# A change to a kernel

A Trainium2 kernel in raw Bass. Each change is traced through the code before it is run; then its result is given, and at the end why.

## The inputs

From the reference program:

~~~python
D_MODEL = 1024
BATCH = 1
SEQ = 512
DEPTH = 1
HEAD_DIM = 64
NSA_HEADS = 8
NSA_KV_HEADS = 2
NSA_REP = NSA_HEADS // NSA_KV_HEADS
CMP_LEN = 32
CMP_STRIDE = 16
CMP_HIDDEN = 256
SLC_LEN = 64
SLC_COUNT = 16
WINDOW = 512
DSA_HEADS = 8
KV_LATENT = 128
IDX_HEADS = 8
IDX_DIM = 64
IDX_TOPK_MAX = 256
N_HEADS_TOTAL = NSA_HEADS + DSA_HEADS
MIX_WIDTH = N_HEADS_TOTAL * HEAD_DIM
N_BUCKETS = 32
BUCKET_EXACT = 16
BUCKET_MAX_DIST = 128
N_EXPERTS = 32
TOP_K = 4
D_EXPERT = D_MODEL
SWIGLU_LIMIT = 7.0
SWIGLU_ALPHA = 1.702
MOE_BLOCK = 128
Q_BLOCK = 128
SLC_Q_BLOCK = 32
FORCE_SCORE = 1e4
LN_EPS = 1e-5
RMS_EPS = 1e-6
DEEPNORM_ALPHA = (2 * DEPTH) ** 0.25
DEEPNORM_BETA = (8 * DEPTH) ** -0.25
IN_COLS = sum(IN_SPLITS)
kernel_name = 'hybrid_nsa_dsa_moe_deepnorm_block'
~~~

The reference program's inputs, by name, type and shape:

~~~text
x: float32 [1, 512, 1024]
c: float32 [1, 1024]
w_ada: float32 [1, 1024, 6144]
b_ada: float32 [1, 6144]
w_in: float32 [1, 1024, 2528]
cmp_k_pos: float32 [1, 32, 64]
cmp_k_w1: float32 [1, 2048, 256]
cmp_k_w2: float32 [1, 256, 64]
cmp_v_pos: float32 [1, 32, 64]
cmp_v_w1: float32 [1, 2048, 256]
cmp_v_w2: float32 [1, 256, 64]
ckv_gain: float32 [1, 128]
kidx_gain: float32 [1, 64]
kidx_bias: float32 [1, 64]
w_uk: float32 [1, 8, 128, 64]
w_uv: float32 [1, 8, 128, 64]
nsa_out_gain: float32 [1, 512]
dsa_out_gain: float32 [1, 512]
rel_bias: float32 [32, 16]
w_out: float32 [1, 1024, 1024]
ln1_gain: float32 [1, 1024]
ln1_bias: float32 [1, 1024]
w_router: float32 [1, 1024, 32]
b_router: float32 [1, 32]
w_gate: float32 [1, 32, 1024, 1024]
b_gate: float32 [1, 32, 1024]
w_up: float32 [1, 32, 1024, 1024]
b_up: float32 [1, 32, 1024]
w_down: float32 [1, 32, 1024, 1024]
b_down: float32 [1, 32, 1024]
ln2_gain: float32 [1, 1024]
ln2_bias: float32 [1, 1024]
~~~

## The kernel

This version passes the check below. Parts that the changes do not touch are left out, as marked.

~~~python
import math
from contextlib import ExitStack
import concourse.bass as bass
import numpy as np
from concourse import mybir
T = 512
D = 1024
P = 128
QT = T // P
KC = D // P
DH = 64
NH = 8
# ... lines 13 to 39 left out
GT = 32
NX = 128
NXL = NX + 4
# ... lines 43 to 45 left out
FIRST_A, FIRST_B = 0, 1
# ... lines 47 to 49 left out
def build_layer(nc, a, out):
    f32, bf16, i32, u32 = mybir.dt.float32, mybir.dt.bfloat16, mybir.dt.int32, mybir.dt.uint32
    ALU, ACT, AX = mybir.AluOpType, mybir.ActivationFunctionType, mybir.AxisListType
    ds = bass.ds
    ctx = ExitStack()
    with ctx:
        def sb(name, shape, dt=f32):
            return ctx.enter_context(nc.sbuf_tensor(name, shape, dt))
        def sem(name):
            return ctx.enter_context(nc.semaphore(name))
        arena = sb("arena", [P, 48, D])
        ring = arena[:, 0:24, :]
        att = arena[:, 24:40, :].rearrange("p a b -> p (a b)")
        hT = arena[:, 40:44, :].rearrange("p a (c t) -> p (a c) t", t=T)
        pa = arena[:, 44:48, :].rearrange("p a b -> p (a b)")
        ringf = ring[:, :, :].rearrange("p a b -> p (a b)")
        hTf = hT[:, :, :].rearrange("p a b -> p (a b)")
        w_in = ringf[:, 0:KC * IN_COLS].rearrange("p (k n) -> p k n", k=KC)
        ada1 = att[:, :].rearrange("p (k n) -> p k n", k=KC)
        def part(first, *shape):
# ... lines 70 to 72 left out
            v = att[:, first:first + n]
# ... lines 74 to 121 left out
        wis = small[:, 204:236].rearrange("p (q n) -> p q n", q=QT)
        st = small[:, 236:260].rearrange("p (q n) -> p q n", q=QT)
        mv = small[:, 260:268].rearrange("p (q n) -> p q n", q=QT)
        ss4, rs4, rk4 = small[:, 268:272], small[:, 272:276], small[:, 276:280]
        usum, umin = small[:, 280:376], small[:, 376:472]
        rsum = small[:, 472:568]
        max8 = small[:, 568:576]
        cnt, need = small[:, 576:577], small[:, 577:578]
        kin = work.rearrange("p (q n) -> p q n", q=QT)
        w2 = ringf[:, 20224:20480].rearrange("p (s f d) -> p s f d", s=2, f=2)
        wukv = ringf[:, 20480:21504].rearrange("p (s h d) -> p s h d", s=2, h=NH)
        sel_s = ringf[:, 21504:23040].rearrange("p (q t) -> p q t", q=3)
        E_sb = ringf[0:16, 21504:21504 + EW]
        selm = ringf[:, 23040:23808].bitcast(bf16).rearrange("p (q t) -> p q t", q=3)
        ada_bias = ringf[:, 20480:21504].rearrange("p (u n) -> p u n", u=4)
        rst, msq, rtmp = small[:, 580:584], small[:, 584:588], small[:, 588:592]
        ones = ringf[:, 24096:24224]
        cone = ringf[:, 24320:24576].bitcast(bf16)
        banks = ctx.enter_context(nc.psum_tensor("banks", [P, 8, 512], f32))
        bank = [banks[:, n, :] for n in range(8)]
        YB = [(bank[m], bank[n]) for m, n in ((7, 0), (1, 2), (3, 4), (1, 2))]
        XB = [(bank[m], bank[n]) for m, n in ((4, 5), (6, 7), (2, 3), (4, 5))]
        e_d = nc.dram_tensor("bias_by_distance", (16, EW), f32).ap()
        w_out = ringf[:, 8192:16384].rearrange("p (k n) -> p k n", k=KC)
        ada_ring = [ringf[:, n * 4096:(n + 1) * 4096].rearrange("p (k n) -> p k n", k=KC) for n in range(4)]
        ada_half = ada_ring + ada_ring
        rows = [att[:, n * D:(n + 1) * D] for n in (0, 1, 2, 3, 6)]
        g1r, sc2r, sh2r, ln1g, ln1b = rows[0:5]
        ln2g, ln2b = arena[:, 24, :], arena[:, 25, :]
        x1 = xn
        yt = ringf[:, 16384:18432].rearrange("p (u n) -> p u n", u=2)
        h2 = ringf[:, 18432:20480].rearrange("p (u n) -> p u n", u=2)
        h2T = [v.rearrange("p (k t) -> p k t", k=KC) for v in (ringf[:, 20480:21504], hTf[:, 0:1024], hTf[:, 1024:2048], ringf[:, 20480:21504])]
        ada_part = ringf[:, 22016:22784].rearrange("p (u n) -> p u n", u=3)
        w_rt = ringf[:, 23808:24064].rearrange("p (k e) -> p k e", k=KC)
        b_rt = ringf[:, 24064:24096]
        ms = master[:, :, :].rearrange("p a b -> p (a b)")
        cb = cbias[:, :, :].rearrange("p a b -> p (a b)")
        TG = cb[:, 0:198].bitcast(bf16).rearrange("p (q e n) -> p q e n", q=QT, n=3)
        posr = cb[:, 200:332].rearrange("p (q n) -> p q n", q=QT)
        moe_cst = cb[:, 332:365]
        iota4 = moe_cst[:, M_IOTA:M_IOTA + GT].unsqueeze(1).to_broadcast([P, 4, GT])
        TGk = cb[:, 365:377].bitcast(bf16).rearrange("p (q n) -> p q n", q=QT)
        ends_i = cb[:, 445:448].bitcast(i32)
        slot_tok, backv, warm = cb[:, 409:410], cb[:, 410:411], cb[:, 411:412]
        land_i, item_i = ([ms[:, 400 * v + c:400 * v + c + w].bitcast(i32) for v in range(2)] for c, w in ((0, NX + 2), (136, NXL)))
        perm_i, done_i, done7_i, base_i = ([ms[:, 400 * v + c:400 * v + c + NE].bitcast(i32) for v in range(2)] for c in (272, 304, 336, 368))
        G2 = cst[:, 256:512]
        lnst = misc[:, 768:816].rearrange("p (q n) -> p q n", q=QT)
        lnmv = misc[:, 816:824].rearrange("p (q n) -> p q n", q=QT)
        lnr = misc[:, 824:832].rearrange("p (n q) -> p n q", q=QT)
        val = misc[:, 832:840].rearrange("p (n v) -> p n v", v=2)
        held = misc[:, 840:846].rearrange("p (n v) -> p n v", v=2)
        idx_g, idx_s = misc[:, 846:847].bitcast(u32), misc[:, 847:848].bitcast(u32)
        lg, sel, eq4, cum4, ex4 = (ringf[:, 21504 + 128 * n:21632 + 128 * n].rearrange("p (q e) -> p q e", q=QT) for n in range(5))
        fresh = ringf[:, 23568:23696].rearrange("p (q e) -> p q e", q=QT)
        selb = ringf[:, 22144:22208].bitcast(bf16).rearrange("p (q e) -> p q e", q=QT)
        m8 = ringf[:, 22208:22240].rearrange("p (q n) -> p q n", q=QT)
        rsm = ringf[:, 22240:22272].rearrange("p (n q) -> p n q", q=QT)
        tc = ringf[0:NE, 22272:22272 + M_W - M_TIE]
        tie, thr = tc[:, 0:33], tc[:, M_THR - M_TIE:M_THR - M_TIE + 16]
        kth, parity = tc[:, M_K - M_TIE:M_K - M_TIE + NX], tc[:, M_PAR - M_TIE:M_PAR - M_TIE + NX]
        ecol = tc[:, M_E - M_TIE:M_E - M_TIE + 1]
        steps = ringf[0:NE, 22592:23120].rearrange("p (e k) -> p e k", k=16)
        n33, key = ringf[0:NE, 23120:23153], ringf[0:NE, 23160:23193]
        tA, tB, tC = (ringf[0:NE, 23200 + 32 * n:23232 + 32 * n] for n in range(3))
        ccol = [ringf[0:NE, 23296 + n:23297 + n] for n in range(24)]
        other_row, curve = (ringf[0:NE, 22592 + 64 * n:22624 + 64 * n] for n in range(2))
        gap_row, chosen_row, square_row, rises = (cst[0:NE, 512 + NE * n:544 + NE * n] for n in range(4))
        nearest, taken = misc[0:NE, 800:801], misc[0:NE, 801:802]
        second2, rest2, size2, place2, before2, start2, ending2, order2, start1, moved = (misc[0:NE, 802 + n:803 + n] for n in range(10))
        kth7, parity7 = (banks[0:NE, 7, 128 * n:128 * n + 128] for n in range(2))
        iota7 = banks[:, 7, 352:480]
        place7, part7, ident7 = (banks[0:NE, 7, 256 + NE * n:288 + NE * n] for n in range(3))
        size_row = cb[0:NE, 413:445]
        starts2 = misc[0:NE, 768:800]
        items2 = identb[0:NE, :]
        loads2, diag2 = (cb[0:NE, 377 + 16 * n:393 + 16 * n].bitcast(bf16) for n in range(2))
        cols2, one2 = cb[0:NE, 198:200].bitcast(bf16), cb[0:NE, 412:413].bitcast(bf16)
        trib = identb
        gcl = cst[:, 0:256]
        sig, ucl = (bank[n][:, 0:256] for n in (5, 6))
        yb, xg = (misc[:, 256 * n:256 * n + 256] for n in range(2))
        hTe = misc[:, 512:768].rearrange("p (k t) -> p k t", k=KC)
# ... lines 206 to 213 stand in the diff
        ft = ringf[:, 4096:8192].rearrange("p (q n) -> p q n", q=QT)
        ada_d = nc.dram_tensor("conditioning", (3, D), f32).ap()
        h2_d = nc.dram_tensor("moe_input", (4 * T, D // 4), f32).ap()
        acc_d = nc.dram_tensor("moe_output", (4 * T, D // 4), f32).ap()
        h2_rows = h2_d.rearrange("(t j) n -> t (j n)", j=4)
        acc_rows = acc_d.rearrange("(t j) n -> t (j n)", j=4)
        bias_d = nc.dram_tensor("expert_bias", (4 * NE, 768), f32).ap()
        bias_rows_d = bias_d.rearrange("(e j) n -> e j n", j=4)
        loads = {}
        def loaded(name):
            if name not in loads:
                loads[name] = sem("ld_" + name)
            return loads[name]
        chain_s = {k: sem("own_" + k) for k in ("dve", "act", "pool")}
        s_bias = sem("bias_table_ready")
        s_bias_sb = sem("bias_table_in_sbuf")
        s_silu = sem("silu_ready")
        s_xT = sem("xT_ready")
        s_ada = sem("ada_ready")
        s_adaT = sem("ada_columns_ready")
        s_hT = sem("hT_ready")
        s_proj = sem("proj_done")
        s_pev = [sem("proj_evac_dve"), sem("proj_evac_act")]
        s_nat = sem("norms_ready")
        s_sqrt = sem("sqrt_done")
# ... lines 239 to 253 left out
        s_relu = sem("relu_ready")
        s_isc = sem("index_score_used")
        s_S = sem("logits_done")
        s_ttr = sem("biased_ready")
        s_exp = sem("exp_ready")
        s_nrm = sem("probs_ready")
        s_T = sem("probs_transposed")
        s_Tev = sem("probsT_in_sbuf")
        s_PV = sem("pv_done")
        s_O, s_oev, s_sq = sem("pair_done"), sem("pair_in_sbuf"), sem("squares_ready")
        s_ss, s_rt, s_mix = sem("squares_summed"), sem("inverse_roots_ready"), sem("mix_ready")
        s_rb = sem("inverse_roots_spread")
        s_sel = sem("selection_ready")
        s_gT, s_gTev = sem("gelu_transposed"), sem("geluT_in_sbuf")
        s_cS, s_cSub, s_cExp, s_cN = sem("cmp_logits"), sem("cmp_shifted"), sem("cmp_exp"), sem("cmp_probs")
        s_cT, s_cTev = sem("cmp_T"), sem("cmp_T_in_sbuf")
        s_hTa, s_gsig, s_tab, s_idb = sem("hT_ready_act"), sem("gates_ready"), sem("table_row_ready"), sem("square_bf16_ready")
        s_quart, s_qev = sem("ada_quarters_done"), sem("ada_quarters_in_sbuf")
        s_y, s_yrd = sem("w_out_done"), sem("y_used")
        s_lv, s_lr, s_xh, s_h2, s_h2st = sem("ln_var"), sem("ln_root"), sem("xhat_ready"), sem("h2_ready"), [sem(f"h2_stored{n}") for n in range(2)]
        s_ab, s_x1 = sem("ln_rows_ready"), sem("x1_ready")
        s_rT, s_rTev, s_rl, s_rex, s_rnm = sem("h2_transposed"), sem("h2T_in_sbuf"), sem("router_logits"), sem("router_exp"), sem("router_max")
        s_selb, s_pos, s_tables = sem("selected_ready"), sem("positions_done"), sem("tables_ready")
        s_rows2, s_pos2 = sem("table_rows_ready"), sem("table_products_done")
        s_below = sem("rows_below_down_units_free")
# ... lines 279 to 285 stand in the diff
        s_gu, s_dn = sem("gate_up_slot_used"), sem("down_slot_used")
        s_oh, s_rtm, s_idx = sem("one_hot_ready"), sem("slots_done"), sem("slot_indices_ready")
        s_val, s_ws, s_ix = sem("slot_values_in_turn"), sem("slot_values_moved_on"), sem("scatter_indices_ready")
        s_g, s_sc = sem("gathered"), sem("scattered")
        s_xe = sem("rows_transposed")
        s_a, s_gdr, s_sig, s_urd = sem("gate_up_done"), sem("gate_read"), sem("sigmoid_ready"), sem("up_read")
        s_pr, s_act = sem("gated_ready"), sem("activations_ready")
        s_at, s_c, s_yb = sem("activations_transposed"), sem("down_done"), sem("y_weighted")
        s_al = [sem(f"moe_output{q}_loaded") for q in range(QT)]
        s_fo, s_out = sem("final_ready"), sem("stored")
        s_past, s_dpast = sem("pool_past_waits"), sem("dve_past_waits")
        proj = [(False, q, nat[:, q, :]) for q in range(QT)]
        proj += [(True, QI + P * j, qiT[:, j, :]) for j in range(4)]
        proj += [(True, KCC, kcT), (True, VCC, vcT), (True, KSC, ksT), (True, KWC, kwT)]
        proj += [(True, QN + P * j, qnT[:, j, :]) for j in range(4)]
        proj += [(True, QD + P * j, qdT[:, j, :]) for j in range(4)]
        NPJ = len(proj)
        def w_in_part(col):
            return 0 if col >= NAT else 1 if col >= QI else 4 if col >= QD else 2 if col >= KCC else 3
        def last_step(p):
            return 8 * p + 7 if p < 4 else 4 * p + 19
        def bias_rows(p):
            return (p, p + 4) if p < 4 else (2 * p, 2 * p + 1)
        def half_of(h):
            return slice(h * DH, (h + 1) * DH)
        def index_bank(n):
            return 4 if n % 2 == (n >= 8) else 6
        def pj_scale(i):
            return -0.125 if (i >= 12) else None
        def pj_wait(eng, i):
            if i < 8:
                eng.wait_ge(s_pev[i % 2], i // 2 + 1)
            else:
                eng.wait_ge(s_pev[1], i - 3)
        blocks = ExitStack()
        block = blocks.enter_context(nc.Block())
        @block.sync
        def _(sp):
            def load(name, dst, src):
                sp.dma_start(dst, src).then_inc(loaded(name), 16)
            def row_load(n, src):
                dst = rows[n] if n < 5 else arena[:, 19 + n, :]
                load("rows", dst, src.to_broadcast([P, D]))
            def ada_load(n):
                c0 = (2, 2, 4, 4, 3, 3, 5, 5)[n] * D + (n % 2) * 512
                load(f"ada{n // 2}", ada_half[n], a["w_ada"][0, :, c0:c0 + 512].rearrange("(k p) n -> p k n", p=P))
            load("cst", cst[:, :], a["k_cst"])
            load("tab", onehot, a["k_onehot"])
            load("tab", tab[0:N_BUCKETS, :], a["rel_bias"])
            with nc.allow_non_contiguous_dma(reason="small vectors with features on partitions"):
                load("bada", cT, a["c"].rearrange("b (k p) -> p (b k)", p=P))
                load("bada", badaT, a["b_ada"][:, 0:2 * D].rearrange("b (k p) -> p (b k)", p=P))
            load("x0", xn[:, 0, :], a["x"][0, 0:P, :])
            for part2 in range(4):
                load(f"ada{part2}", ada1[:, 2 * part2:2 * part2 + 2, :],
                     a["w_ada"][0, part2 * 256:(part2 + 1) * 256, 0:2 * D].rearrange("(k p) n -> p k n", p=P))
            for n, (src, dst, w) in enumerate(W_IN_MOVES):
                if n == 4:
                    load("x", xn[:, 1:QT, :], a["x"][0, P:T, :].rearrange("(q p) n -> p q n", p=P))
                load(f"w_in{w_in_part(dst)}", w_in[:, :, dst:dst + w],
                     a["w_in"][0, :, src:src + w].rearrange("(k p) n -> p k n", p=P))
            with nc.allow_non_contiguous_dma(reason="small vectors with features on partitions"):
                for s, n in enumerate(("cmp_k_pos", "cmp_v_pos")):
                    load("small", pos2[:, s, :], a[n][0].rearrange("(l p2) d -> (p2 d) l", p2=2))
                load("small", ckvg, a["ckv_gain"].rearrange("a p -> p a"))
                for half in range(2):
                    hs = slice(half * DH, (half + 1) * DH)
                    load("small", kig[hs], a["kidx_gain"].rearrange("a p -> p a"))
                    load("small", kib[hs], a["kidx_bias"].rearrange("a p -> p a"))
                for g in range(NG):
# ... lines 356 to 379 left out
            for s, src in enumerate((kcT, vcT)):
                for g in range(NG):
                    for lp in range(2):
                        sp.dma_start(X[lp * DH:(lp + 1) * DH, s, g, 0:T - 1],
                                     src[g * DH:(g + 1) * DH, lp:T - 1 + lp]).then_inc(s_X, 16)
            sp.wait_ge(s_proj, 12)
            for m in range(2):
                load("w1", w1[1][:, :, m, :], a["cmp_v_w1"][0].rearrange("(k m p) f -> p m k f", m=2, p=P)[:, m])
            sp.wait_ge(s_proj, NPJ)
            sp.wait_ge(s_cmp, 1)
            for n in range(4):
                ada_load(n)
            for n, c in enumerate((2, 4, 3, 5)):
                for j in range(4):
                    c0 = c * D + 256 * j
                    load("ada_bias", ada_bias[32 * j:32 * j + 32, n, :], a["b_ada"][:, c0:c0 + 256].to_broadcast([32, 256]))
            sp.wait_ge(s_sel, 3)
            load("w_rt", w_rt, a["w_router"][0].rearrange("(k p) n -> p k n", p=P))
            load("w_rt", b_rt, a["b_router"].to_broadcast([P, NE]))
            masters_after(0)
            sp.wait_ge(s_quart, 2)
            ada_load(4)
            ada_load(5)
            masters_after(1)
            sp.wait_ge(s_quart, 3)
            ada_load(6)
            ada_load(7)
# ... lines 407 to 418 stand in the diff
                sp.dma_start(arena[:, rows2, :], src).then_inc(s_wd[q] if ready is None else ready, 16)
            def bias_load(sem_, c0, c1, e, b):
                dst = brow[1:P:GT, b, c0:c1]
                if type(b) is not int:
                    dst = dst.rearrange("p a n -> p (a n)")
# ... lines 424 to 432 stand in the diff
            load("w_out", w_out[:, 4:8, :], a["w_out"][0, 512:1024, :].rearrange("(k p) n -> p k n", p=P))
            masters_after(3)
            sp.wait_ge(s_qev, 4)
            load("ada_d", ada_d.rearrange("u (j n) -> j u n", j=4), ada_part[0:P:32, :, :])
            sp.wait_ge(s_O, 4)
            for n, name in enumerate(("b_gate", "b_up", "b_down")):
                load("b_exp", bias_d[:, 256 * n:256 * n + 256], a[name][0].rearrange("e (j n) -> (e j) n", j=4))
            sp.wait_ge(loaded("ada_d"), 16)
            for n in range(3):
                row_load(n, ada_d[n:n + 1, :])
            row_load(3, a["ln1_gain"])
            row_load(4, a["ln1_bias"])
            masters_after(4)
            masters_after(5)
            sp.wait_ge(s_T, NS)
            load("x", x1, a["x"].rearrange("b (q p) n -> p (b q) n", p=P))
# ... lines 449 to 461 stand in the diff
                sp.wait_ge(s_x1, q + 1)
                sp.dma_start(acc_rows[q * P:(q + 1) * P, :], x1[:, q, :]).then_inc(s_zst, 16)
            rows_out(0)
            rows_out(1)
            rows_out(2)
            sp.wait_ge(s_idb, 2)
            load("cst", moe_cst, a["k_moe"][:, 0:M_TIE])
# ... lines 469 to 483 stand in the diff
            bias_load(s_bd, 512, 768, eB, 1)
            for n in range(2):
                sp.wait_ge(s_h2st[n], 32)
            sp.wait_ge(s_rT, QT)
            for q in (0, 1):
                down_load(q, eA, 0)
            for q in (0, 1):
                down_load(q, eB, 24, s_wdb)
            sp.wait_ge(s_zst, 16 * QT)
            for q in (2, 3):
                down_load(q, eB, 24, s_wdb)
            sp.wait_ge(s_below, 1)
            for q in (2, 3):
                down_load(q, eA, 0)
            sp.wait_ge(s_wdb, 64)
            for q in range(4):
                sp.wait_ge(s_wd[q], 16)
                sp.sem_inc(s_wd[q], 16)
            sp.wait_ge(s_tables, 1)
            n_items = sp.value_load(ends_i[0:1, 0:1], min_val=NE, max_val=NX)
# ... lines 504 to 523 stand in the diff
                for q in range(4):
                    if q == 3:
                        sp.wait_ge(s_c, done + 1)
                    elif q:
                        sp.wait_ge(s_dn, done * 3 + q)
                    sp.wait_ge(s_wd[q], x * 16)
                    down_load(q, e, first)
            with sp.Fori(2, CHOSEN_FIRST + 2) as x:
                reload(x, 0)
            sp.wait_ge(s_tables, 2)
            with sp.Fori(CHOSEN_FIRST + 2, NE) as x:
                reload(x, 1)
            sp.wait_ge(s_gu, n_items * 7)
            row_load(5, a["ln2_gain"])
            row_load(6, a["ln2_bias"])
            sp.wait_ge(s_sc, n_items * 16 + 32)
            for q in range(QT):
                sp.dma_start(acc[:, q, :], acc_rows[q * P:(q + 1) * P, :]).then_inc(s_al[q], 16)
            for q in range(QT):
                sp.wait_ge(s_fo, q + 1)
                sp.dma_start(out[0, q * P:(q + 1) * P, :], ft[:, q, :]).then_inc(s_out, 16)
            sp.wait_ge(s_out, 16 * QT)
        @block.gpsimd
        def _(pool):
            pool.wait_ge(loaded("cst"), 16)
# ... lines 549 to 564 left out
            def link(ins):
                own[0] += 1
                ins.then_inc(chain_s["pool"], 1)
                pool.wait_ge(chain_s["pool"], own[0])
            def squares(p):
                pool.wait_ge(s_oev, p + 1)
                n, first = p // 4, p % 4 == 0
                own_sq = sqs[n] if first else sq[:, 2 * n + 1, :]
                if first:
# ... lines 574 to 587 left out
            pool.wait_ge(loaded("rows"), 80)
# ... lines 589 to 606 left out
            def gather(ready, free):
                pool.wait_ge(s_idx, ready)
                if free is not None:
# ... lines 610 to 618 left out
            def scatter(moved, weighted, landed):
                pool.wait_ge(s_ix, moved)
                pool.wait_ge(s_yb, weighted)
                pool.wait_ge(s_sc, landed)
# ... lines 623 to 637 left out
            n_items = pool.value_load(ends_i[0:1, 0:1], min_val=NE, max_val=NX)
# ... lines 639 to 646 left out
        def _(pe):
# ... lines 648 to 658 left out
            def x_transposes(q):
                for k in range(KC):
# ... lines 661 to 665 left out
            for k in range(KC):
                if k % 2 == 0:
                    pe.wait_ge(loaded(f"ada{k // 2}"), 16)
                for c in range(4):
                    last = nc.tensor.matmul(bank[7][32 * c:32 * c + 32, :], siluc[:, k:k + 1].to_broadcast([P, 32]),
                                            ada1[:, k, c * 512:(c + 1) * 512], start=(k == 0), stop=(k == KC - 1))
# ... lines 672 to 745 left out
            for i, (tr, where, _dst) in enumerate(proj):
# ... lines 747 to 762 left out
                for k in range(KC):
                    if not tr:
                        last = nc.tensor.matmul(b[:, 0:NATW], hT[:, k, where * P:(where + 1) * P],
                                                w_in[:, k, NAT:NAT + NATW], start=(k == 0), stop=(k == KC - 1))
                        continue
                    last = nc.tensor.matmul(b[:, :], w_in[:, k, where:where + P], hT[:, k, :], start=(k == 0), stop=(k == KC - 1))
# ... lines 769 to 779 left out
            def quarters_part(i, m):
# ... lines 781 to 783 left out
                for k in (2 * m, 2 * m + 1):
                    for j in range(4):
                        last = nc.tensor.matmul(bank[7][32 * j:32 * j + 32, 0:256], siluc[:, k:k + 1].to_broadcast([P, 32]),
                                                ada_half[2 * i + j // 2][:, k, (j % 2) * 256:(j % 2 + 1) * 256],
                                                start=(k == 0), stop=(k == KC - 1))
# ... lines 789 to 810 left out
            def mixed(q, n, k0, k1):
                for k in range(k0, k1):
                    pe.wait_ge(s_mix, k + 1 if k >= 4 else 4)
                    last = nc.tensor.matmul(YB[q][n][:, :], mixT[:, k, q * P:(q + 1) * P], w_out[:, k, n * 512:(n + 1) * 512],
                                            start=(k == 0), stop=(k == KC - 1))
                if k1 == KC:
# ... lines 817 to 836 left out
            def logits(s):
# ... lines 838 to 840 left out
                if s == 32 and masked is False:
# ... lines 842 to 864 left out
            def outputs(s):
# ... lines 866 to 882 left out
                if p < 4 and s == last_step(p):
                    pe.wait_ge(s_cTev, 2)
                    rows32 = slice(CP * p, CP * p + CP)
# ... lines 886 to 905 left out
            for n in range(2):
                mixed(0, n, 4, KC)
            mixed(1, 1, 0, 4)
            for n in range(2):
                mixed(1, n, 4, KC)
            def router_transposes(q):
# ... lines 912 to 915 left out
                for k in range(KC):
                    last = nc.tensor.transpose(bank[b + k // 4][:, (k % 4) * P:(k % 4 + 1) * P], h2[:, q % 2, k * P:(k + 1) * P], ident)
                last.then_inc(s_rT, 1)
            def router_logits(q):
                pe.wait_ge(s_rTev, 2 * q + 2)
                for k in range(KC):
                    last = nc.tensor.matmul(bank[7 if q < 3 else 0][:, q * NE:(q + 1) * NE], h2T[q][:, k, :], w_rt[:, k, :], start=(k == 0), stop=(k == KC - 1))
                last.then_inc(s_rl, 1)
            for n in range(2):
                mixed(2, n, 0, KC)
            pe.wait_ge(s_yrd, 2)
            mixed(3, 0, 0, KC)
# ... lines 928 to 930 left out
            mixed(3, 1, 0, KC)
# ... lines 932 to 945 left out
                                     start=(q2 == 0), stop=(q2 == q))
            for q in range(QT):
                nc.tensor.matmul(bank[6][0:NE, 0:NE], cone[:, 0:NE], selb[:, q, :], start=(q == 0), stop=(q == QT - 1))
            for q in range(QT):
                last = nc.tensor.matmul(bank[6][0:NE, NE:NE + 1], selb[:, q, :], cone[:, 0:1], start=(q == 0), stop=(q == QT - 1))
            last.then_inc(s_pos, 1)
            for n in range(4):
                last = nc.tensor.matmul(bank[n][:, :], cone[:, 0:P], cone[:, :], start=True, stop=True)
            last.then_inc(s_open, 1)
            def slots():
                for q in range(QT):
                    last = nc.tensor.matmul(bank[4][:, 0:6], OH[:, q, :], TGk[:, q, :], start=(q == 0), stop=(q == QT - 1))
                last.then_inc(s_rtm, 1)
            pe.wait_ge(s_selb, 3)
            for q in range(QT):
                last = nc.tensor.matmul(bank[4][:, 0:3], OH[:, q, :], TGk[:, q, 0:3], start=(q == 0), stop=(q == QT - 1))
            last.then_inc(s_pos, 1)
            pe.wait_ge(s_oh, 1)
            for q in range(QT):
                last = nc.tensor.matmul(bank[4][:, 3:6], OH[:, q, :], TGk[:, q, 3:6], start=(q == 0), stop=(q == QT - 1))
            last.then_inc(s_rtm, 1)
            def strip(j):
                return slice(GT * j, GT * j + GT)
            def quarter(j):
                return slice(256 * j, 256 * j + 256)
# ... lines 971 to 980 stand in the diff
                pe.wait_ge(s_wd[q], landed)
                for c in range(2):
                    for j in range(4):
                        last = nc.tensor.matmul(bank[2 * b + 1][strip(j), 0:256], actT[:, q, c, :], DN(b, q, c)[:, quarter(j)],
                                                start=False, stop=(q == 3 and c == 1), skip_group_check=True)
                last.then_inc(s_c if q == 3 else s_dn, 1)
            def down_begins(b, landed, ready):
                pe.wait_ge(s_at, ready)
                pe.wait_ge(s_db, ready)
                for q in (0, 1):
                    down(b, q, landed)
            pe.sem_inc(s_gu, 6)
            pe.sem_inc(s_dn, 2)
            pe.wait_ge(s_oh, 2)
            pe.wait_ge(s_idx, 1)
            slots()
            pe.wait_ge(loaded("cst"), 48)
            pe.wait_ge(s_gb, 1)
            pe.wait_ge(s_xe, 1)
            for k in range(KC):
                gate_up(0, k, 64 if k >= 4 else 32)
            def land(m, v):
                return pe.value_load(land_i[v][0:1, ds(m, 1)], min_val=0, max_val=NE - 1)
            def table_products(v):
                pe.wait_ge(s_rows2, v + 1)
# ... lines 1006 to 1015 left out
            def gate_up_begins(b, m, at):
                pe.wait_ge(s_gb, m + 1)
                pe.wait_ge(s_xe, m + 1)
                for k in range(6):
                    gate_up(b, k, at * 32 + 32)
            def second_half(b, m, at, at1):
                down_begins(1 - b, at1 * 16 + 16, m)
                for k in (6, 7):
                    gate_up(b, k, at * 32 + 32)
# ... lines 1025 to 1040 left out
            n_items = pe.value_load(ends_i[0:1, 0:1], min_val=NE, max_val=NX)
            n_pairs = pe.value_load(ends_i[0:1, 1:2], min_val=NE // 2, max_val=NX // 2)
# ... lines 1043 to 1069 left out
        def _(act):
# ... lines 1071 to 1075 left out
            for q in range(QT):
                act.wait_ge(s_xT, q + 1)
                for k in range(4, KC):
                    nc.scalar.activation(hT[:, k, q * P:(q + 1) * P], XB[q][1][:, (k - 4) * P:(k - 3) * P], ACT.Identity, bias=adaT[:, k:k + 1],
                                         scale=adaT[:, 8 + k:9 + k]).then_inc(s_hTa, 1)
            def projected(i):
                act.wait_ge(s_proj, i + 1)
                dst = proj[i][2]
                src = bank[i % 4][:, 0:dst.shape[-1]]
                sc = pj_scale(i)
                nc.scalar.activation(dst, src, ACT.Copy, scale=1.0 if sc is None else sc).then_inc(s_pev[1], 1)
# ... lines 1087 to 1195 left out
            n_items = act.value_load(ends_i[0:1, 0:1], min_val=NE, max_val=NX)
# ... lines 1197 to 1201 left out
            def link(ins):
                own[0] += 1
                ins.then_inc(chain_s["act"], 1)
                act.wait_ge(chain_s["act"], own[0])
# ... lines 1206 to 1218 left out
        def _(dve):
            own = [0]
            def link(ins):
                own[0] += 1
                ins.then_inc(chain_s["dve"], 1)
                dve.wait_ge(chain_s["dve"], own[0])
# ... lines 1225 to 1249 left out
            for i in range(0, 8, 2):
                dve.wait_ge(s_proj, i + 1)
                dst = proj[i][2]
                src = bank[i % 4][:, 0:dst.shape[-1]]
                nc.vector.tensor_copy(dst, src).then_inc(s_pev[0], 1)
# ... lines 1255 to 1400 left out
            def scaled(n, first, end):
                dve.wait_ge(s_rb, n + 1)
                for k in range(4 * n + first, 4 * n + end):
# ... lines 1404 to 1437 left out
            def statistics(src, q):
                for half in range(2):
                    last = nc.vector.bn_stats(lnst[:, q, half * 6:(half + 1) * 6], src[:, half * 512:(half + 1) * 512])
# ... lines 1441 to 1443 left out
            def choices():
                dve.wait_ge(s_rl, 3)
                qs, n = slice(0, 3), 3
# ... lines 1447 to 1475 left out
            dve.wait_ge(loaded("rows"), 80)
            for q in range(QT):
# ... lines 1478 to 1490 left out
                for half in range(2):
                    hs = slice(half * 512, (half + 1) * 512)
# ... lines 1493 to 1510 left out
            def rows_transposed(landed):
                dve.wait_ge(s_g, landed)
                nc.vector.transpose(hTe, xg.rearrange("p (t k) -> p k t", k=KC)).then_inc(s_xe, 1)
# ... lines 1514 to 1540 left out
            def scatter_indices(moved, landed):
                dve.wait_ge(s_ws, moved)
                dve.wait_ge(s_sc, landed)
# ... lines 1544 to 1548 left out
            def gate_up_bias(b, landed, read):
                dve.wait_ge(s_bg, landed)
# ... lines 1551 to 1553 left out
            def down_bias(b, landed, read):
                dve.wait_ge(s_bd, landed)
# ... lines 1556 to 1558 left out
            def load_of(m, v):
                return dve.value_load(land_i[v][0:1, ds(m, 1)], min_val=0, max_val=NE - 1) * 16 + 16
            def expert_of(m, v):
                return ds(dve.value_load(item_i[v][0:1, ds(m, 1)], min_val=0, max_val=NE), 1)
# ... lines 1563 to 1583 left out
            first = slice(FIRST_A, FIRST_A + 1)
            one_hot_rows(first).then_inc(s_selb, 1)
# ... lines 1586 to 1598 left out
            one_hot_weights(first)
# ... lines 1600 to 1605 left out
            one_hot(slice(FIRST_B, FIRST_B + 1))
            moved_on(1, 1, 2, 2)
            gate_up_bias(1, 32, 0)
            (rank, cum, total, inA1, sumA, gap, fill, inA, turn, second, place, nA, rest, nB, pairs, kcol, ends_at, passed) = ccol[0:18]
            n_row, key_row, key_col, n_col = n33[:, 0:NE], key[:, 0:NE], key[:, NE:NE + 1], n33[:, NE:NE + 1]
            def total_where(mask, dst):
                link(nc.vector.tensor_tensor_reduce(out=tC, in0=mask, in1=n_row, scale=1.0, scalar=0.0,
                                                    op0=ALU.mult, op1=ALU.add, accum_out=dst))
            def row_of(col, dst):
                link(nc.vector.transpose(dst, col.to_broadcast([NE, NE])))
# ... lines 1616 to 1618 left out
            def body_front(b, m, here, landed, bias_landed):
# ... lines 1620 to 1625 left out
                if type(m) is not int or m != 2:
# ... lines 1627 to 1635 left out
            def body_back(m, landed, v=1):
                if type(m) is int and m == 2:
# ... lines 1638 to 1640 left out
                if type(m) is int and m == 9:
                    tables_kept(1)
                if type(m) is int and m == 0:
                    one_hot(slice(FIRST_B, FIRST_B + 1))
                elif type(m) is not int or m > 1:
                    one_hot(expert_of(m + 3, v))
                scatter_indices(m + 3, landed)
            def switching_curve():
                nc.vector.tensor_scalar(kcol, ecol, NE + 1.0, None, ALU.add)
                link(nc.vector.scalar_tensor_tensor(ends_at, cum, RATE, rank, ALU.mult, ALU.subtract))
                link(nc.vector.scalar_tensor_tensor(ends_at, second, 1e3, ends_at, ALU.mult, ALU.add))
                link(nc.vector.tensor_scalar(ends_at, ends_at, LEAD - RATE / 2 - AFTER, None, ALU.add))
                row_of(ends_at, curve)
# ... lines 1654 to 1656 left out
                row_of(passed, curve)
# ... lines 1658 to 1678 left out
            def table_rows():
                order_so_far()
                link(nc.vector.tensor_scalar(part7, square_row, place2, None, ALU.is_lt))
                link(nc.vector.tensor_tensor_reduce(out=part7, in0=part7, in1=size_row, scale=1.0, scalar=0.0,
                                                    op0=ALU.mult, op1=ALU.add, accum_out=before2))
                link(nc.vector.scalar_tensor_tensor(start2, before2, 2.0, rest2, ALU.mult, ALU.add))
                nc.vector.tensor_tensor(moved, start2, start1, ALU.subtract)
                link(nc.vector.transpose(starts2, start2.to_broadcast([NE, NE])))
                link(nc.vector.scalar_tensor_tensor(ending2, size2, 2.0, start2, ALU.mult, ALU.add))
                nc.vector.tensor_scalar(items2, kth7, start2, None, ALU.is_ge)
                link(nc.vector.tensor_scalar(part7, starts2, start2, 0.0, ALU.is_lt, ALU.add, accum_out=order2))
                nc.vector.tensor_scalar(diag2, ident7, moved, None, ALU.mult)
                nc.vector.tensor_scalar(loads2, kth7[:, 0:NE], order2, None, ALU.is_equal)
                link(nc.vector.scalar_tensor_tensor(items2, kth7, ending2, items2, ALU.is_lt, ALU.mult))
                nc.vector.tensor_copy(cols2[:, 1:2], order2)
                nc.vector.tensor_scalar(cols2[:, 2:3], start2, -1.0, None, ALU.add)
                nc.vector.tensor_copy(start1, start2)
                nc.vector.scalar_tensor_tensor(items2, parity7, second2, items2, ALU.is_equal, ALU.mult).then_inc(s_rows2, 1)
            def tables_kept(v):
                dve.wait_ge(s_pos2, v + 1)
                starts, items, lands = bank[4][:, 32:64], bank[4][0:1, 64:64 + NX], bank[4][0:1, 192:192 + NX]
                experts, before_it, streams = (bank[4][0:1, 320 + NE * n:352 + NE * n] for n in range(3))
                nc.vector.memset(item_i[v][0:1, NX:NXL], NE)
                nc.vector.memset(land_i[v][0:1, NX:NX + 2], 0)
                nc.vector.tensor_scalar(item_i[v][0:1, 0:NX], items, float(NE), None, ALU.add)
# ... lines 1704 to 1710 stand in the diff
                dve.wait_ge(s_tables, v + 1)
            link(nc.vector.tensor_tensor(steps, bank[6][0:NE, 0:NE + 1].unsqueeze(2).to_broadcast([NE, NE + 1, 16]),
                                         thr.unsqueeze(1).to_broadcast([NE, NE + 1, 16]), ALU.is_gt))
            link(nc.vector.tensor_reduce(n33, steps, AX.X, ALU.add))
            link(nc.vector.tensor_tensor(n33, n33, key, ALU.max))
            rows_transposed(16)
            slot_values(2, 3)
            one_hot(first)
            nc.vector.tensor_reduce(total, n_row, AX.X, ALU.add)
            link(nc.vector.scalar_tensor_tensor(key, n33, float(NE), tie, ALU.mult, ALU.add))
            nc.vector.tensor_scalar(tB, key_row, key_col, 0.0, ALU.is_gt, ALU.add, accum_out=rank)
            link(nc.vector.tensor_scalar(tA, key_row, key_col, None, ALU.is_ge))
            total_where(tA, cum)
            link(nc.vector.tensor_scalar(inA1, cum, 2.0, total, ALU.mult, ALU.is_le))
            row_of(inA1, tA)
            total_where(tA, sumA)
            link(nc.vector.scalar_tensor_tensor(gap, total, 0.5, sumA, ALU.mult, ALU.subtract))
            link(nc.vector.tensor_scalar(fill, rank, gap, float(NE - 1), ALU.add, ALU.is_ge))
            link(nc.vector.scalar_tensor_tensor(fill, rank, NE - 1.5, fill, ALU.is_lt, ALU.mult))
            link(nc.vector.tensor_tensor(inA, inA1, fill, ALU.max))
            nc.vector.tensor_scalar(turn, rank, -2.0, 128.0, ALU.mult, ALU.add)
            link(nc.vector.tensor_scalar(second, inA, -1.0, 1.0, ALU.mult, ALU.add))
            link(nc.vector.scalar_tensor_tensor(place, turn, second, rank, ALU.mult, ALU.add))
            row_of(place, tA)
            nc.vector.tensor_copy(place7, tA)
            nc.vector.tensor_copy(size_row, n_row)
            nc.vector.tensor_copy(size2, n_col)
            nc.vector.tensor_copy(second2, second)
            nc.vector.tensor_copy(cols2[:, 0:1], ecol)
            nc.vector.tensor_copy(cols2[:, 3:4], second)
# ... lines 1741 to 1746 left out
            nc.vector.tensor_tensor(rest2, rest, second, ALU.mult)
# ... lines 1748 to 1778 left out
            n_items = dve.value_load(ends_i[0:1, 0:1], min_val=NE, max_val=NX)
            n_pairs = dve.value_load(ends_i[0:1, 1:2], min_val=NE // 2, max_val=NX // 2)
# ... lines 1781 to 1787 left out
            dve.wait_ge(loaded("rows"), 112)
            for q in range(QT):
# ... lines 1790 to 1795 left out
                link(nc.vector.scalar_tensor_tensor(t, acc[:, q, :], lnmv[:, q, 0:1], ln2g, ALU.add if q else ALU.subtract, ALU.mult))
                nc.vector.scalar_tensor_tensor(t, t, lnr[:, 1, q:q + 1], ln2b, ALU.mult, ALU.add).then_inc(s_fo, 1)
        blocks.close()
def constants():
# ... lines 1800 to 1825 left out
    moe[:, M_K:M_K + NX] = np.arange(NX)
    moe[:, M_PAR:M_PAR + NX] = np.arange(NX) % 2
# ... lines 1828 to 1842 left out
~~~

## The check

Each version is built for the chip and then run in the instruction-level simulator with its race detector on. The run must end, and the outputs must be finite and agree with the reference within bounds. A version can fail by a data race, a semaphore race, a deadlock, NaN or inf, wrong values, a read of memory that it has not written, or a refusal by the build. The simulator fills memory that was never written with NaN and refuses most reads of bytes that still belong to an earlier tile.

## Change 1, to the kernel above

~~~diff
--- before.py
+++ after.py
@@ -206,8 +206,6 @@
         brow = ms[:, 0:1536].rearrange("p (b n) -> p b n", b=2)
         actT = ms[:, 1536:1792].rearrange("p (q c t) -> p q c t", q=4, c=2)
         OH = ms[:, 1792:2048].bitcast(bf16).rearrange("p (q n) -> p q n", q=QT)
-        def GU(b, k, m):
-            return arena[:, 24 * b + 2 * k + m, :]
         def DN(b, q, c):
             return arena[:, 24 * b + 16 + 2 * q + c, :]
         acc = ringf[:, 0:4096].rearrange("p (q n) -> p q n", q=QT)
@@ -279,7 +277,7 @@
         s_zero, s_zst = sem("zero_ready"), sem("moe_output_begun")
         s_gb, s_db = sem("gate_up_bias_in_bank"), sem("down_bias_in_bank")
         s_free, s_open = sem("ring_part_free"), sem("expert_banks_open")
-        s_wg = [sem(f"gate_up{k}_loaded") for k in range(KC)]
+        s_wg = [sem(f"gate_up_pair{i}_loaded") for i in range(KC // 2)]
         s_wd = [sem(f"down{q}_loaded") for q in range(4)]
         s_wdb = sem("second_down_loaded")
         s_bg, s_bd = sem("gate_up_bias_loaded"), sem("down_bias_loaded")
@@ -407,12 +405,10 @@
             masters_after(2)
             def row_of(first, n):
                 return first + n if type(first) is int else ds(first + n, 1)
-            def gate_up_load(k, e, first, m):
-                dst = arena[:, row_of(first, 2 * k + m), :]
-                if type(first) is not int:
-                    dst = dst.rearrange("p a n -> p (a n)")
-                src = a["w_up" if m else "w_gate"][0, e].rearrange("a (p k) n -> k p (a n)", k=KC)[k]
-                sp.dma_start(dst, src).then_inc(s_wg[k], 16)
+            def gate_up_load(i, e, first, m):
+                rows2 = slice(first + 4 * i + 2 * m, first + 4 * i + 2 * m + 2) if type(first) is int else ds(first + (4 * i + 2 * m), 2)
+                src = a["w_up" if m else "w_gate"][0, e].rearrange("a (p i k) n -> i p (a k) n", i=KC // 2, k=2)[i]
+                sp.dma_start(arena[:, rows2, :], src).then_inc(s_wg[i], 16)
             def down_load(q, e, first, ready=None):
                 rows2 = slice(first + 16 + 2 * q, first + 18 + 2 * q) if type(first) is int else ds(first + (16 + 2 * q), 2)
                 src = a["w_down"][0, e].rearrange("a (p q c) n -> q p (a c) n", q=4, c=2)[q]
@@ -424,9 +420,9 @@
                 sp.dma_start(dst, bias_rows_d[e, :, c0:c1].rearrange("a j n -> (a j) n")).then_inc(sem_, 16)
             eA, eB = slice(FIRST_A, FIRST_A + 1), slice(FIRST_B, FIRST_B + 1)
             sp.wait_ge(s_quart, 4)
-            for k in range(4):
+            for i in range(2):
                 for m in range(2):
-                    gate_up_load(k, eA, 0, m)
+                    gate_up_load(i, eA, 0, m)
             sp.wait_ge(s_quart, 5)
             for g in range(NG):
                 load("w_out", w_out[half_of(g), 0:4, :], a["w_out"][0, 256 * g:256 * g + 256, :].rearrange("(j d) n -> d j n", d=DH))
@@ -449,13 +445,13 @@
             sp.wait_ge(s_PV, NS)
             sp.wait_ge(s_ss, 2)
             sp.wait_ge(loaded("b_exp"), 48)
-            def second(k):
-                if k < 4:
-                    sp.wait_ge(s_wg[k], 32)
+            def second(i):
+                if i < 2:
+                    sp.wait_ge(s_wg[i], 32)
                 for m in range(2):
-                    gate_up_load(k, eB, 24, m)
-            for k in (2, 4, 5, 6, 7):
-                second(k)
+                    gate_up_load(i, eB, 24, m)
+            for i in (2, 3):
+                second(i)
             def rows_out(q):
                 sp.wait_ge(s_h2, q + 1)
                 sp.dma_start(h2_rows[q * P:(q + 1) * P, :], h2[:, q % 2, :]).then_inc(s_h2st[q % 2], 16)
@@ -469,15 +465,15 @@
             load("cst", tc, a["k_moe"][0:NE, M_TIE:M_W])
             sp.wait_ge(s_mix, 8)
             sp.wait_ge(s_free, 1)
-            for k in range(4, KC):
-                sp.wait_ge(s_wg[k], 32)
+            for i in range(2, KC // 2):
+                sp.wait_ge(s_wg[i], 32)
                 for m in range(2):
-                    gate_up_load(k, eA, 0, m)
+                    gate_up_load(i, eA, 0, m)
             bias_load(s_bg, 0, 512, eA, 0)
             bias_load(s_bd, 512, 768, eA, 0)
             rows_out(3)
-            for k in (0, 1, 3):
-                second(k)
+            for i in range(2):
+                second(i)
             sp.wait_ge(s_bg, 16)
             sp.wait_ge(s_bd, 16)
             bias_load(s_bg, 0, 512, eB, 1)
@@ -504,20 +500,20 @@
             def reload(x, v):
                 e = ds(sp.value_load(perm_i[v][0:1, ds(x, 1)], min_val=0, max_val=NE - 1), 1)
                 done = sp.value_load(done_i[v][0:1, ds(x, 1)], min_val=1, max_val=NX)
-                done7 = sp.value_load(done7_i[v][0:1, ds(x, 1)], min_val=7, max_val=7 * NX)
+                done7 = sp.value_load(done7_i[v][0:1, ds(x, 1)], min_val=8, max_val=7 * NX + 1)
                 b = sp.value_load(base_i[v][0:1, ds(x, 1)], min_val=0, max_val=1)
                 first = b * 24
                 sp.wait_ge(s_bg, x * 16)
                 sp.wait_ge(s_gu, done7)
                 bias_load(s_bg, 0, 512, e, ds(b, 1))
-                for k in range(KC):
-                    if k == KC - 1:
+                for i in range(KC // 2):
+                    if i == KC // 2 - 1:
                         sp.wait_ge(s_a, done)
-                    elif k:
-                        sp.wait_ge(s_gu, done7 + k)
-                    sp.wait_ge(s_wg[k], x * 32)
+                    elif i:
+                        sp.wait_ge(s_gu, done7 + 2 * i)
+                    sp.wait_ge(s_wg[i], x * 32)
                     for m in range(2):
-                        gate_up_load(k, e, first, m)
+                        gate_up_load(i, e, first, m)
                 sp.wait_ge(s_dn, done * 3)
                 sp.wait_ge(s_bd, x * 16)
                 bias_load(s_bd, 512, 768, e, ds(b, 1))
@@ -971,10 +967,12 @@
             def two(v):
                 return v.rearrange("p (m n) -> p m n", m=2)
             def gate_up(b, k, landed):
-                pe.wait_ge(s_wg[k], landed)
+                if k % 2 == 0:
+                    pe.wait_ge(s_wg[k // 2], landed)
+                pair = arena[:, 24 * b + 4 * (k // 2):24 * b + 4 * (k // 2) + 4, :].rearrange("p (m r) n -> p m r n", m=2)
                 for j in range(4):
                     last = nc.tensor.matmul(two(bank[2 * b][strip(j), :]), hTe[:, k, :],
-                                            arena[:, 24 * b + 2 * k:24 * b + 2 * k + 2, quarter(j)],
+                                            pair[:, :, k % 2, quarter(j)],
                                             start=False, stop=(k == KC - 1), skip_group_check=True)
                 last.then_inc(s_a if k == KC - 1 else s_gu, 1)
             def down(b, q, landed):
@@ -1704,7 +1702,8 @@
                 nc.vector.tensor_scalar(perm_i[v][0:1, :], experts, float(NE), None, ALU.add)
                 nc.vector.tensor_copy(land_i[v][0:1, 0:NX], lands)
                 nc.vector.tensor_scalar(done_i[v][0:1, :], before_it, 0.0, None, ALU.max)
-                nc.vector.tensor_scalar(done7_i[v][0:1, :], before_it, 0.0, 7.0, ALU.max, ALU.mult)
+                link(nc.vector.tensor_scalar(done7_i[v][0:1, :], before_it, 0.0, 7.0, ALU.max, ALU.mult))
+                nc.vector.tensor_scalar(done7_i[v][0:1, :], done7_i[v][0:1, :], 1.0, None, ALU.add)
                 nc.vector.tensor_copy(base_i[v][0:1, :], streams)
                 nc.vector.scalar_tensor_tensor(posr[:, :, 0:NE], starts.unsqueeze(1).to_broadcast([P, QT, NE]), 16.0, posr[:, :, 0:NE],
                                                ALU.mult, ALU.add).then_inc(s_tables, 1)
~~~

### Trace

1. The diff in order:
 - `GU`, a view of one arena row, is removed.
 - `s_wg` shrinks from 8 semaphores to 4, one per pair of k.
 - `gate_up_load` moves two arena rows per DMA, at `first + 4*i + 2*m`.
 - The first A loads run over i = 0, 1.
 - `second` takes pairs. The early B loads become i = 2, 3.
 - Later A loads are i = 2, 3, and later B loads are i = 0, 1.
 - `reload` waits on `s_gu` for `done7 + 2*i`. The bounds of `done7` become 8 and 7*NX+1.
 - PE `gate_up` waits once per pair and reads through the strided view `pair`.
 - `tables_kept` links the `done7_i` write and adds 1 to it.

2. Source and destination of a load. The old source `"a (p k) n"` with k=8 picks feature 8p+k. The new one, `"a (p i k) n"`, picks 8p+2i+r. For i=2, r=1 that is 8p+5, which is old k=5. The destination for i=2, m=1, first=0 is rows 10 and 11, holding up k=4 and up k=5. Shapes are [128, 2, 1024] on both sides, the form that `down_load` already has. The DMA steps partitions only in dim 0, and its last dim is contiguous.

3. The PE read. For b=0, k=5: `pair = arena[:, 8:12, :]` split into m and r. Index r=1 gives rows 9 (gate 5) and 11 (up 5). By step 2, row 9 is first+4*2+0+1 and row 11 is first+8+2+1. The operand is [128, 2, 256] with a step of 2048 elements, and the output `two(bank[...])` is [32, 2, 256]. Each later dim stays inside one partition's arena row. The layout is consistent.

4. Does each wait on `s_wg` name the right load? Per expert, a pair gets two DMAs of 16, which is 32. For i=0,1, A lands first (32), and `second` waits for 32 before B is issued (64). PE waits 32 for k=0 and k=2 of A. For i=2,3, B lands first (32), then `sp.wait_ge(s_wg[i], 32)`, then A (64). PE waits 64 for k=4 and k=6. The next item, B, waits 1*32+32=64 on every pair. `reload` at x=2 waits 64, and at x=31 waits 992. No increments of two loads mix beneath a wait. The odd k has no wait of its own, but it follows the even k on PE, whose wait covered both rows.

5. Are the early loads landing on live bytes? A i=0,1 writes rows 0 to 7, as k=0..3 did, after the same `s_quart` 4. B i=2,3 writes rows 32 to 39, as k=4..7 did. Old k=2, rows 28 and 29, now waits until after `rows_out(3)`, which is only later. B i=0,1 writes rows 24 to 31, including rows 24..27 and 30 of `rows`, at the place where k=0,1,3 wrote them. A i=2,3 follows `s_mix` 8 and `s_free` 1 as before. Nothing here is issued sooner.

6. The counter `s_gu`. PE runs `pe.sem_inc(s_gu, 6)` and then adds one per k<7. After k of item n (from 1) the count is 6+7(n-1)+k+1 = 7n+k. `done7` is now 7n+1. Pair 0 waits 7n+1, so k=1 is finished. Pair 1 waits 7n+3, so k=3 is finished. Pair 2 waits 7n+5, so k=5 is finished. Pair 3 waits `s_a` for n, which k=7 raises. The Trainium skill's tensor engine page states that matmuls complete in program order, so k=6 is finished too. `reload` is safe at n=1 (8, 10, 12), n=60 (421, 423, 425) and the last item.

7. Can the longer wait lock up? Items up to `done` use only loads issued earlier on the SP queue, before the `reload` loops or by earlier trips of `reload`, including their down weights. The SP queue waits for k=1 instead of k=0 of such an item, and nothing that PE needs for it stands behind this wait. No cycle appears.

8. The `done7_i` write. The first write is linked, so the in-place add reads finished data. The final `.then_inc(s_tables, 1)` is on a later Vector instruction. Maximum 7*128+1=897 is exact and equals the new bound. `tables_kept(1)` is called at an integer m, so the link's Python count is a straight-line one.

9. Other users of the moved rows: which arena rows are overwritten after the loop? `sp.wait_ge(s_gu, n_items * 7)` is followed by `row_load(5, a["ln2_gain"])` and `row_load(6, a["ln2_bias"])`. With `arena[:, 19 + n, :]` these write rows 24 and 25. By step 6 the value 7*n_items means only that k=0 of the last item has finished. In the old layout rows 24 and 25 were gate 0 and up 0 of stream B, both read by k=0 alone, so the wait fitted exactly.

10. In the new layout row 24 is 24+0+0+r=0, gate k=0, and row 25 is r=1, gate k=1. The matmuls of k=1 for b=1 read `pair[:, 0, 1, ...]`, which is row 25. Their increment brings `s_gu` to 7*n_items+1, one above the wait. Is there another wait between? The last `reload` (x=31) waits for an item before its own expert's items, and its later `s_dn` and `s_c` waits use the same `done`. `s_sc` is waited on only after both row loads. So the DMA into row 25 is not ordered after the four k=1 matmuls of the last item if that item is in stream B.

11. Is the last item in B? Items go to streams by parity (`parity7` against `second2`), and `n_pairs` counts pairs of them. An even `n_items` ends in B. The lines that form `n_items` and the PE loop are left out, so this stays probable rather than proved. With an odd count the last user of row 25 is an earlier item and no race exists.

12. Weighing: layout, load counts and reload waits agree, and no deadlock is seen. The one open access is `row_load(6)` into row 25 against the last item's k=1 matmuls, a write after a read that nothing orders. The race detector should report it before values matter, leaving the forecast at a data race, with the parity of `n_items` as the main doubt.

Verdict before the run: it fails with a data race (chance of passing: 14 in 100).

### Result

The version failed with a data race.

~~~text
RaceCondition: Single-core race (core 0)
WRITE(arena) without proper synchronization with prior op READ(arena) which is PE instruction #6792, but this WRITE is only synchronized with PE instructions through #6791. The current op is SDMA packets on HWDGE queue of SP (qSPDynamicHW) engines 0,1,2,3,4,5,6,7,8,9,10,11,12,13,14,15 (#568 on engine 0).
Prior Instruction I-3686 :  PE Matmult out=[dt.float32@banks_set+1024:[[4096, 32], [1, 512]]] in=[dt.float32@arena_set+25600:[[49152, 128], [2048, 2], [1, 256]], dt.float32@misc_set+544:[[848, 128], [1, 32]]] start_tensor_calc=False stop_tensor_calc=False tile_size=(128, 32) tile_position=(0, 0) 
Current Instruction I-770 :  SP DMACopy out=[dt.float32@arena_set+25600:[[49152, 128], [1, 1024]]] in=[dt.float32@in_ln2_bias_set:[[0, 128], [1, 1024]]] queue=qSPDynamicHW mode=Copy oob_is_err=True cce_op=AluOpType.bypass single_packet=False ant_dge_precooked=True  update:S[ld_rows]+=16
~~~

## Trying a fix

Steps 9 and 10 found it: the write at arena offset 25600 is `row_load(6, a["ln2_bias"])` into row 25, and PE #6792 is the k=1 read, `hTe` at misc 544. The wait `n_items * 7` reaches only #6791; it must count one more.

~~~diff
--- before.py
+++ after.py
@@ -530,5 +530,5 @@
             with sp.Fori(CHOSEN_FIRST + 2, NE) as x:
                 reload(x, 1)
-            sp.wait_ge(s_gu, n_items * 7)
+            sp.wait_ge(s_gu, n_items * 7 + 1)
             row_load(5, a["ln2_gain"])
             row_load(6, a["ln2_bias"])
~~~

After k=1 of the last item `s_gu` stands at 7*n_items+1, so the new wait covers all four readers of row 25, and row 24 with them. PE raises the count further without needing these loads, so no lock-up is expected. The later accumulator loads still follow `s_sc`. The expression has the form of `n_items * 16 + 32`. The remaining doubt is a second fault that the first report hid, in the left-out loop. Chance of passing: 91 in 100.

The patched version passed the check.

The run confirms that one more count orders both row loads under this check; the patched version was not run on a chip. The patch cures the fault and keeps the pair layout. It orders one access more than it must: `row_load(5, a["ln2_gain"])` into row 24, which k=0 alone reads, now also waits for k=1. The last turns of the PE loop are left out, so that `s_gu` reaches 7*n_items+1 there is borne out by the run that ended, not by printed lines. Placing `row_load(6, a["ln2_bias"])` after the wait on `s_sc` would be another mend, not run.

## Why change 1 failed

The checker's rule, as printed, is that a write must be synchronized with the prior read. Before the change row 25 held the up weights of k=0, so the old threshold covered its last reader.

A chip has the same unordered accesses. `gate_up` puts no wait between k=0 and k=1, so timing alone would protect the last item's weights. Whether values would actually spoil is not run.

The trace in hindsight. The forecast was right. Step 10 decided it, and step 9 supplied the change of meaning of row 25; both hold. Step 11 rested on left-out lines for "An even `n_items` ends in B"; the message settles the doubt for this run, since it places the unordered read in stream B. One sentence of step 5 is false: "Nothing here is issued sooner". The early B loads into rows 32 to 39 used to stand behind the wait of `second(2)` for `s_wg[2]` at 32, and now no such wait precedes them. They still follow the waits on `s_PV`, `s_ss` and `loaded("b_exp")`, and this is not the fault reported. The pass of the patched version, which leaves the pair layout, the `s_wg` counts, the `done7` waits and the linked `done7_i` write alone, supports the rest of steps 2 to 8 under this check.

To carry over. When a change moves data within a shared buffer, recompute for every other write into that buffer which reads now touch its bytes and which of them its semaphore threshold proves finished.
